# A change to a kernel

A Trainium2 kernel in raw Bass. Each change is traced through the code before it is run; then its result is given, and at the end why.

## The inputs

From the reference program:

~~~python
D_MODEL = 1024
BATCH = 1
SEQ = 512
DEPTH = 2
CHUNK = 64
N_A_LAYERS = DEPTH // 2
N_B_LAYERS = DEPTH - N_A_LAYERS
A_HEADS = 8
A_DQK = D_MODEL // 16
A_DV = D_MODEL // 8
A_QK = A_HEADS * A_DQK
A_V = A_HEADS * A_DV
A_IN = 2 * A_QK + 2 * A_V + 2 * A_HEADS
B_HEADS = 16
B_DH = D_MODEL // B_HEADS
B_DIM = B_HEADS * B_DH
LEFT_CHUNKS = 8
BAND = (LEFT_CHUNKS + 1) * CHUNK
MAX_REL = 256
N_REL = 2 * MAX_REL + 1
D_FF = -(-8 * D_MODEL // (3 * 256)) * 256
EPS = 1e-6
NEG_INIT = -1e30
DEPTH_2 = 1
HEAD_DIM = 64
DA_HEADS = 4
DA_QK = DA_HEADS * 2 * HEAD_DIM
DA_V = DA_HEADS * 2 * HEAD_DIM
NA_HEADS = 8
NA_W = NA_HEADS * HEAD_DIM
GRID_W = 64
NA_ROWS = 8
NA_COLS = 16
Q_BLOCK = 128
D_FF_2 = int(math.ceil(8 * D_MODEL / 3 / 256) * 256)
IN_COLS = 2 * DA_QK + DA_V + 3 * NA_W + 2 * D_MODEL
NEG = -1e30
_drawn_inputs = setup_inputs
def setup_inputs(seed=0):
    out = dict(first_inputs(seed))
    for name, value in second_inputs(seed + 1).items():
        if name != "x":
            out[name + "_2"] = value
    return out
def setup_inputs(seed=0):
    import zlib
    import numpy as np
    out = dict(_drawn_inputs(seed))
    spreads = {}
    factors = {'b_rel_bias': 3.807,
     'kv_norm_g': 3.245,
     'lambda_q1_2': 8.0,
     'subln_w_2': 3.631,
     'rpb_2': 4.007,
     'post_mix_w_2': 3.373,
     'pre_ffn_w_2': 3.435,
     'post_ffn_w_2': 4.84}
    for name, (base, spread) in spreads.items():
        noise = np.random.default_rng([zlib.crc32(name.encode()), seed]).standard_normal(out[name].shape)
        drawn = base * np.exp(spread * noise) if base else spread * noise
        out[name] = __import__('jax').numpy.asarray(drawn.astype(out[name].dtype))
    for name, factor in factors.items():
        out[name] = (out[name] * factor).astype(out[name].dtype)
    return out
~~~

## The kernel

This version passes the check below. Parts that the changes do not touch are left out, as marked.

~~~python
import math
from contextlib import ExitStack
import concourse.bass as bass
from concourse import mybir
F32 = mybir.dt.float32
F32R = mybir.dt.float32r
ACT = mybir.ActivationFunctionType
ALU = mybir.AluOpType
P = 128
S = 512
D = 1024
DT = D // P
TT = S // P
EPS = 1e-6
CHUNK = 64
A_HEADS, A_DQK, A_DV = 8, 64, 128
B_HEADS, DH = 16, 64
# ... lines 18 to 30 left out
GHEAD, BGATE2, SUBLN, NGAIN = 80, 88, 104, 105
# ... lines 32 to 36 left out
    def __init__(self, name, kind, blocks, kt=DT):
        self.name, self.kind, self.blocks, self.kt = name, kind, blocks, kt
def plan():
    st = {}
    def add(name, kind, blocks, kt=DT, squares=False):
# ... lines 42 to 47 left out
    for f in range(3):
# ... lines 49 to 66 left out
        for half, kt in enumerate(HALVES):
            add(f"up{f}{half}", "up", kt)
            add(f"down{f}{half}", "down", 8, kt=kt, squares=(half == 1))
    b = h = r = s = 0
    order = list(st.values())
    for x in order:
        assert x.blocks % 2 == 0 or x.blocks == 1
        x.b0, x.h0, x.r0, x.s0 = b, h, r, s
        b += x.blocks
# ... lines 76 to 82 stand in the diff
def weights_of(stage):
    return stage.kt * (P if stage.kind == "down" else 256)
class Stream:
    def __init__(self, st, names, rate):
        self.blocks = [(st[n], i) for n in names for i in range(st[n].blocks)]
        self.first = self.blocks[0][0].b0
        units = [(stage, i, u) for stage, i in self.blocks for u in range(stage.units)]
        assert sum(rate) == len(units), (sum(rate), len(units))
# ... lines 91 to 102 left out
        return next((s for s, e in enumerate(self.ended) if b in e), -1)
    def splits(self, step):
# ... lines 105 to 112 stand in the diff
C_RATE = [6] * 24 + [7] * 8 + [4] * 2
C_SCORE0, C_TURN0, C_INV0, C_HEAD0 = 2 * B_STEPS, 2 * B_STEPS, B_STEPS, B_HEADS // 2
# ... lines 115 to 118 left out
def build(nc, x, a_w_in, a_b_gate, a_g_head, a_w_out, b_w_q, b_rel_bias, b_w_o, kv_norm_g, w_kv,
# ... lines 120 to 127 left out
    with ExitStack() as ctx:
        def sem(name):
            return ctx.enter_context(nc.semaphore(name))
        def sb(name, shape, dt=F32):
            return ctx.enter_context(nc.sbuf_tensor(name, shape, dt))
        ident = sb("ident", [P, P])
        ones = sb("ones", [P, P])
        gains = sb("gains", [P, NGAIN + DT])
# ... lines 136 to 143 left out
        eps = sb("eps", [P, 2])
# ... lines 145 to 153 left out
        def at(name, kb, shape, dt=F32):
            return nc.alloc_sbuf_tensor_at(name, shape, dt, offset=region_base + int(kb * KB))
# ... lines 156 to 167 left out
        rpsrc = at("rpsrc", 54, [NA_HEADS * 15, 31])
        rppad = at("rppad", 55, [NA_HEADS * 15, RPW])
# ... lines 170 to 182 stand in the diff
        brow = at("brow", 74.5, [16, 1])
        ut = at("ut", 74.75, [P, TT, A_HEADS])
        gi = at("gi", 76, [16, S])
        gf = at("gf", 78, [A_HEADS, S])
        lf = at("lf", 80, [A_HEADS, S])
# ... lines 188 to 201 stand in the diff
        relb = at("relb", 40, [P, 2, 2, S])
        yh = at("yh", 0, [P, DT, S], F32R)
        yl = at("yl", 16, [P, DT, S], F32R)
        cva = at("cva", 16, [P, TT, 512])
        qkb = at("qkb", 24, [P, DT, S])
        cvb = at("cvb", 40, [P, TT, 512])
# ... lines 208 to 218 left out
        psum = ctx.enter_context(nc.psum_tensor("psum", [P, 8, S], F32))
# ... lines 220 to 224 left out
        block_out = sem("block_out")
# ... lines 226 to 235 left out
        tab_in, tab_step, tab_out = sem("tab_in"), sem("tab_step"), sem("tab_out")
        relb_in, relb_ready = [sem("relb_in0"), sem("relb_in1")], sem("relb_ready")
        q_hi, q_lo = sem("q_hi"), sem("q_lo")
        rpt_in, rpt_ready = [sem("rpt_in0"), sem("rpt_in1")], sem("rpt_ready")
        const = sem("const")
        gain_t, gain_out, gain_ready = sem("gain_t"), sem("gain_out"), sem("gain_ready")
        xt_done, xt_out = sem("xt_done"), sem("xt_out")
        wg_hi, wg_lo, g_done, g_step, g_act = sem("wg_hi"), sem("wg_lo"), sem("g_done"), sem("g_step"), sem("g_act")
# ... lines 244 to 254 stand in the diff
            sem(n) for n in ("d_sq", "d_ss", "d_ln", "d_rs", "d_full", "absd_ready", "absd_scaled"))
        post_scaled, rt_done, rt_out, post_ready, tok_rs, ot_done, ot_out, stored = (
            sem(n) for n in ("post_scaled", "rt_done", "rt_out", "post_ready", "tok_rs", "ot_done", "ot_out", "stored"))
# ... lines 258 to 260 left out
        a_stream = Stream(st, a_names, A_RATE)
# ... lines 262 to 276 left out
        def _(sp):
# ... lines 278 to 308 left out
            def load(s, name, j, par):
# ... lines 310 to 312 left out
                if s.kind == "merge":
                    c = (b - s.b0) * P
                    for w, r, k in ((w_in[0][:, 4096:5120], 0, DT), (w_branch_a[0], DT, 4), (w_branch_b[0], DT + 4, 4)):
                        dst = stage[:, par, r * P:(r + k) * P].rearrange("p (k n) -> p k n", k=k)
# ... lines 317 to 406 left out
        def _(pool):
# ... lines 408 to 422 left out
            for half in range(2):
                pool.wait_ge(const, 9 + half)
                m = namask[64 * half:64 * half + 64, 16:64]
                nc.gpsimd.affine_select(out=m, in_=m, compare_op=ALU.is_ge, fill=UP * NEG,
                                        base=GRID_W - 1 - 16 + NA_COLS // 2, pattern=[[-1, 48]],
                                        channel_multiplier=-1).then_inc(const, 1)
            for half in range(2):
                pool.wait_ge(const, 11 + half)
                m = namask[64 * half:64 * half + 64, 0:48]
                nc.gpsimd.affine_select(out=m, in_=m, compare_op=ALU.is_ge, fill=UP * NEG,
# ... lines 433 to 439 stand in the diff
                d = pt[:, a, t, 0:P]
                nc.gpsimd.affine_select(out=d, in_=d, compare_op=ALU.is_ge, fill=0.0, base=0,
                                        pattern=[[1, P]], channel_multiplier=-1).then_inc(a_mask, 1)
            pool.wait_ge(a_mask, A_HEADS * TT)
# ... lines 444 to 457 left out
        def _(act):
# ... lines 459 to 463 left out
            def part_hi(which, t, src):
                n, hi, lo, gain = SPLIT[which]
                nc.scalar.activation(hi[:, bass.ds(t, 1), :], src, ACT.Identity,
                                     scale=gains[:, bass.ds(t + gain, 1)]).then_inc(n_hi, 1)
            def outputs(name, b, i, par):
                two = st[name].kind != "down"
                act.wait_ge(block_out, b + 1)
                for a in range(2 if two else 1):
# ... lines 472 to 479 left out
                    if name == "down01":
                        nc.scalar.activation(x2h[:, bass.ds(t, 1), :], tile, ACT.Identity,
                                             scale=gains[:, bass.ds(t + MIX1, 1)]).then_inc(q_hi, 1)
                    nc.scalar.activation(work[:, buf:buf + 1, :], tile, ACT.Square).then_inc(tile_sq, 1)
                    if name == "down21":
                        nc.scalar.activation(post[:, bass.ds(t, 1), :], tile, ACT.Identity,
                                             scale=gains[:, bass.ds(t + POSTFFN, 1)]).then_inc(post_ready, 1)
                    if name == "down11":
                        nc.scalar.activation(work[:, 2 + par:3 + par, :], tile, ACT.Square,
                                             scale=gains[:, bass.ds(t + FINAL, 1)]).then_inc(tile_sq2, 1)
# ... lines 490 to 499 left out
            def merge_epilogue(j, par):
                act.wait_ge(m_in, j + 1)
                nc.scalar.activation(work[:, 2 * par, :], work[:, 2 * par, :], ACT.Sigmoid,
                                     bias=gains[:, bass.ds(j + BGATE2 + DT, 1)]).then_inc(m_sig, 1)
                nc.scalar.activation(za[:, bass.ds(j, 1), :], za[:, bass.ds(j, 1), :], ACT.Sigmoid,
                                     bias=gains[:, bass.ds(j + BGATE2, 1)]).then_inc(m_sig, 1)
# ... lines 506 to 533 left out
            def split_of(b):
                s = blocks[b]
# ... lines 536 to 550 stand in the diff
                act.wait_ge(g_step, 2)
                act.dma_start(gf[:, :], gi[A_HEADS:2 * A_HEADS, :]).then_inc(gf_in, 16)
# ... lines 553 to 555 left out
                act.wait_ge(const, 9)
                nc.scalar.copy(selr[:, :, :], sel[:, :, :]).then_inc(g_act, 1)
                act.wait_ge(g_step, 3)
                nc.scalar.activation(lf[:, :], lf[:, :], ACT.Exp, scale=-1.0).then_inc(g_act, 1)
                act.wait_ge(g_act, 2)
                nc.scalar.activation(lf[:, :], lf[:, :], ACT.Ln, bias=1.0).then_inc(g_act, 1)
# ... lines 562 to 617 stand in the diff
                        for b in a_stream.ended[s - 1]:
                            if blocks[b].kind == "gate":
                                gate_logarithm(b)
                linear("A_outB")
            def attention_b():
# ... lines 623 to 630 left out
                for s in range(B_STEPS + 2):
                    if s < B_STEPS:
                        n = (s % TT + 1) * P
                        for a in range(2):
# ... lines 635 to 637 left out
                            nc.scalar.activation(row, row, ACT.Exp, bias=rowmax[:, g:g + 1], scale=-1.0,
                                                 accum_out=rowsum[:, g:g + 1]).then_inc(s_exp, 1)
                    u = s - 1
                    if 0 <= u < B_STEPS:
                        p, qt = divmod(u, TT)
                        n = qt + 1
                        if qt == 0:
# ... lines 645 to 651 stand in the diff
                        act.wait_ge(pv_done, p + 1)
                        nc.scalar.copy(yh[:, p, :], psum[:, 7, :]).then_inc(y_hi, 1)
# ... lines 654 to 656 left out
            def root(k):
                act.wait_ge(norm_sum, k + 1)
                nc.scalar.activation(rs[:, :], psum[:, 4, :], ACT.Sqrt, bias=eps[:, 0:1]).then_inc(norm_root, 1)
# ... lines 660 to 676 left out
            def attention_c():
# ... lines 678 to 688 left out
                for s in range(C_STEPS + 2):
# ... lines 690 to 697 left out
                    head = n - 1
                    if 0 <= head < DA_HEADS and part == 2:
# ... lines 700 to 702 left out
                        nc.scalar.activation(ss[:, :], ss[:, :], ACT.Exp, scale=-0.5).then_inc(d_rs, 1)
                    if 0 <= head < DA_HEADS and part == 3:
                        act.wait_ge(d_full, head + 1)
                        nc.scalar.copy(yah[:, head, :], yaw[:, head, :]).then_inc(y_hi, 1)
                    u = s - 1
                    if 0 <= u < C_STEPS:
                        qt = u % TT
                        if qt == 0 and u:
# ... lines 711 to 717 stand in the diff
                        if head < DA_HEADS:
                            nc.scalar.activation(ss[:, :], psum[:, 7, :], ACT.Square).then_inc(d_sq, 1)
                        else:
                            nc.scalar.copy(ybh[:, head - DA_HEADS, :], psum[:, 7, :]).then_inc(y_hi, 1)
# ... lines 722 to 763 left out
            nc.scalar.activation(rst[:, :, :], psum[:, 4, 0:TT * 8].rearrange("p (t h) -> p t h", t=TT), ACT.Sqrt,
                                 bias=eps[:, 0:1]).then_inc(norm_root, 1)
        @block.vector
        def _(dve):
# ... lines 768 to 800 left out
            def epilogue(name, b, i, par):
                s = st[name]
                ps = psum[:, 2 * par:2 * par + 2, :]
                both = rs[:, :].unsqueeze(1).to_broadcast([P, 2, S])
                dve.wait_ge(mm_done, b + 1)
                if name[:3] in ("A_q", "A_k"):
                    t = 2 * int(name[3]) + 4 * "qk".index(name[2])
                    vec.tensor_tensor(qk[:, t:t + 2], ps, both, ALU.mult).then_inc(block_out, 1)
                elif name[:3] in ("C_q", "C_k"):
                    t = 2 * int(name[4]) + 4 * "qk".index(name[2])
                    dst = (qk if name[3] == "a" else qkb)[:, t:t + 2]
                    vec.tensor_tensor(dst, ps, both, ALU.mult).then_inc(block_out, 1)
                elif name[:3] == "C_v":
                    dve.wait_ge(rst_ready, 3)
                    c = int(name[4])
# ... lines 816 to 825 stand in the diff
                elif name[:3] in ("B_k", "B_q"):
                    c = int(name[3])
                    dst = bk[:, 2 * c:2 * c + 2] if name[2] == "k" else bq[:, 2 * (c % 2):2 * (c % 2) + 2]
                    vec.tensor_tensor(dst, ps, both, ALU.mult).then_inc(block_out, 1)
                elif s.kind == "partial":
                    vec.tensor_tensor(res[:, 2 * i:2 * i + 2, :], res[:, 2 * i:2 * i + 2, :], ps,
# ... lines 832 to 840 stand in the diff
                    vec.tensor_tensor(work[:, 2 + par, :], ps[:, 1, :], rs[:, :], ALU.mult).then_inc(block_out, 1)
# ... lines 842 to 904 left out
            def epilogue_of(b):
                s = blocks[b]
# ... lines 907 to 915 stand in the diff
                norm_scale(0)
                dve.wait_ge(g_done, 1)
                vec.tensor_tensor(gi[:, :], psum[0:16, 7, :], rs[0:16, :], ALU.mult).then_inc(g_step, 1)
                dve.wait_ge(g_step, 1)
                vec.tensor_scalar(gi[:, :], gi[:, :], brow[:, 0:1], None, ALU.add).then_inc(g_step, 1)
# ... lines 921 to 928 left out
                vec.tensor_tensor(lf[:, :], gf[:, :], lf[:, :], ALU.subtract).then_inc(g_step, 1)
                dve.wait_ge(g_step, 5)
                vec.tensor_tensor_scan(gb[:, :], ones[0:A_HEADS, 0:1].to_broadcast([A_HEADS, S]), lf[:, :], 0.0,
                                       ALU.mult, ALU.add).then_inc(g_step, 1)
                dve.wait_ge(g_step, 6)
                vec.tensor_tensor(gu[:, :], gi[0:A_HEADS, :], gb[:, :], ALU.subtract).then_inc(g_step, 1)
                dve.wait_ge(g_step, 7)
# ... lines 936 to 950 stand in the diff
                    p, j = divmod(s, A_PHASES)
# ... lines 952 to 961 left out
                    def probabilities(t):
                        for a in range(2):
                            g, n = 8 * p + 2 * t + a, S - t * P
                            c = 2 * P if t == 3 else 0
                            dve.wait_ge(a_s, 8 * p + 8 if t >= 2 else g + 1)
                            dve.wait_ge(a_mask, g + 1)
# ... lines 968 to 1006 stand in the diff
                split_of(first + 1)
# ... lines 1008 to 1011 left out
                for s in range(B_STEPS + 3):
                    p, qt = divmod(s, TT)
# ... lines 1014 to 1214 left out
        def _(pe):
            mm = nc.tensor.matmul
# ... lines 1217 to 1240 left out
            def multiply(name, b, par, first):
                s = st[name]
                pe.wait_ge(w_lo, b + 1)
                if not isinstance(b, int) or b >= 2:
                    pe.wait_ge(block_out, b - 1)
                if first:
                    sem_, count = ready(name)
# ... lines 1248 to 1254 stand in the diff
                            if first and t == 0:
                                pe.wait_ge(sem_, count + k + 1)
                            last = three(o, inh[:, k, t * P:(t + 1) * P], inl[:, k, t * P:(t + 1) * P],
                                         whp[:, k * 256:(k + 1) * 256], wlp[:, k * 256:(k + 1) * 256],
                                         k == 0, k == kt - 1)
                elif s.kind == "down":
                    for k in range(kt):
# ... lines 1262 to 1265 left out
                else:
                    order = [(a, k) for k in range(kt) for a in range(2)] if first else [
                        (a, k) for a in range(2) for k in range(kt)]
                    for a, k in order:
# ... lines 1270 to 1272 left out
                        last = three(psum[:, 2 * par + a, :], whp[:, c:c + P], wlp[:, c:c + P],
                                     inh[:, k, :], inl[:, k, :], k == 0, k == kt - 1)
                last.then_inc(mm_done, 1)
            def unit(s, i, u):
                b = s.b0 + i
                par = b % 2
                if u == 0:
                    pe.wait_ge(w_lo, b + 1)
# ... lines 1281 to 1287 stand in the diff
                        last = three(o, inh[:, k, t * P:(t + 1) * P], inl[:, k, t * P:(t + 1) * P],
                                     whp[:, k * 256:(k + 1) * 256], wlp[:, k * 256:(k + 1) * 256],
                                     k == 0, k == s.kt - 1)
                else:
                    a, k = divmod(u, s.kt)
                    if s.kind == "partial" and i == a == 0:
                        pe.wait_ge(a_lo if s.name == "A_outA" else y_lo, k + 1)
# ... lines 1295 to 1302 left out
            def attention_a():
# ... lines 1304 to 1306 left out
                turn_rs(0)
                multiply("A_v0", 2, 0, False)
# ... lines 1309 to 1316 stand in the diff
                    def scores(t):
                        g, n = 8 * p + 2 * t, S - t * P
                        c = 2 * P if t == 3 else 0
                        for a in range(2):
                            rows = slice(A_DQK * a, A_DQK * a + A_DQK)
                            mm(psum[:, 4 + a, c:c + n], qk[rows, 4 + p, t * P:(t + 1) * P], qk[rows, p, t * P:S],
                               start=True, stop=True).then_inc(a_s, 1)
# ... lines 1324 to 1371 stand in the diff
                first = st["B_k0"].b0
                multiply("B_k0", first, 0, True)
# ... lines 1374 to 1376 left out
                for s in range(B_STEPS + 2):
                    p, qt = divmod(s, TT)
                    if s < B_STEPS:
# ... lines 1380 to 1383 left out
                        for a in range(2):
                            rows = slice(DH * a, DH * a + DH)
                            mm(psum[:, 4 + a, 0:n], bq[rows, p % 4, qt * P:(qt + 1) * P], bk[rows, p, 0:n],
                               start=True, stop=True).then_inc(s_done, 1)
                    if qt == 1 and p >= 1:
                        pe.wait_ge(t_out, 8 * p)
                        pe.wait_ge(y_lo, p - 1)
                        if p % 2:
                            pe.wait_ge(block_out, st[f"B_v{p // 2}"].b0 + 1)
# ... lines 1393 to 1399 stand in the diff
                    if s == 1:
                        pe.wait_ge(rst_ready, 2)
# ... lines 1402 to 1412 left out
            def attention_c():
# ... lines 1414 to 1420 left out
                for s in range(C_STEPS + 2):
                    n, qt = divmod(s, TT)
                    head = n - 1
                    if s < C_STEPS:
# ... lines 1425 to 1429 left out
                        for a in range(2):
                            rows = slice(DH * a, DH * a + DH)
                            mm(psum[:, 4 + a, :], t[rows, n % 4, qt * P:(qt + 1) * P], t[rows, 4 + n % 4, :],
                               start=True, stop=True).then_inc(s_done, 1)
                    if head >= 0 and qt == 1:
                        pe.wait_ge(t_out, c_turns(TT * n))
                        pe.wait_ge(y_lo, C_HEAD0 + head)
# ... lines 1437 to 1448 stand in the diff
                        pe.wait_ge(d_sq, head + 1)
                        pe.wait_ge(t_out, c_turns(s - 1))
                        mm(psum[:, 6, :], ones[:, :], ss[:, :], start=True, stop=True).then_inc(d_ss, 1)
# ... lines 1452 to 1584 left out
~~~

## The check

Each version is built for the chip and then run in the instruction-level simulator with its race detector on. The run must end, and the outputs must be finite and agree with the reference within bounds. A version can fail by a data race, a semaphore race, a deadlock, NaN or inf, wrong values, a read of memory that it has not written, or a refusal by the build. The simulator fills memory that was never written with NaN and refuses most reads of bytes that still belong to an earlier tile.

## Change 1, to the kernel above

~~~diff
--- before.py
+++ after.py
@@ -76,7 +76,7 @@
         h += x.blocks if x.kind == "up" else 0
         r += DT if x.squares else 0
         s += DT if x.kind in ("residual", "down", "store") else 0
-        x.units = 16 if x.kind == "tokens" else 2 * x.kt
+        x.units = 16 if x.kind in ("tokens", "gate") else 2 * x.kt
     for x, y in zip(order, order[1:] + [None]):
         x.next = y
     return st
@@ -105,8 +105,8 @@
         last = self.first + len(self.blocks)
         return [b + 2 for b in ([self.first - 1] if step == -1 else self.ended[step] if step < len(self.ended) else [])
                 if b + 2 <= last]
-A_PAIRS, A_PHASES = A_HEADS // 2, 5
-A_RATE = [6, 9, 7, 7, 15, 7, 9, 7, 7, 16, 7, 9, 7, 7, 13, 6, 9, 7, 7, 14, 6, 5, 5]
+A_PAIRS, A_PHASES = A_HEADS // 2, 6
+A_RATE = [6, 7, 7, 7, 7, 10] * 4 + [9, 7]
 B_STEPS = 4 * B_HEADS // 2
 B_RATE = [8] * 6 + [6] * 16 + [5] * 10 + [7] * 2
 C_STEPS, DA_STEPS = 4 * (DA_HEADS + NA_HEADS // 2), 4 * DA_HEADS
@@ -170,13 +170,13 @@
         gload = at("gload", 72, [P, P])
         lrow = at("lrow", 75, [1, 4, DH])
         qk = at("qk", 0, [P, DT, S])
-        av = at("av", 16, [P, A_HEADS, TT, P])
-        og = at("og", 32, [P, DT, S])
-        ygh = at("ygh", 32, [P, DT, S], F32R)
+        av = at("av", 16, [P, A_HEADS, TT, A_DV + 1])
+        og = at("og", 32.5, [P, A_HEADS, TT, A_DV])
+        ygh = at("ygh", 32.5, [P, DT, S], F32R)
         ygl = at("ygl", 16, [P, DT, S], F32R)
-        pt = at("pt", 48, [P, 2, 4, S])
-        hs = at("hs", 64, [P, 2, S])
-        hq = at("hq", 68, [P, 2, S])
+        pt = at("pt", 48.5, [P, 2, 4, S])
+        hs = at("hs", 64.5, [P, 2 * TT, A_DV])
+        hq = at("hq", 68.5, [P, 2 * TT, A_DV])
         wg = at("wg", 73, [P, DT, 16])
         wgh = at("wgh", 73.5, [P, DT, 16], F32R)
         wgl = at("wgl", 74, [P, DT, 16], F32R)
@@ -188,14 +188,15 @@
         gb = at("gb", 82, [A_HEADS, S])
         gu = at("gu", 84, [A_HEADS, S])
         gm = at("gm", 86, [40, S])
-        gn = at("gn", 88, [40, S])
+        gn = at("gn", 88, [A_HEADS, S])
         sel = at("sel", 90, [40, A_HEADS, P])
         selr = at("selr", 94, [40, A_HEADS, P], F32R)
         gmx = at("gmx", 98, [40, S], F32R)
-        gnx = at("gnx", 100, [40, S], F32R)
-        efl = at("efl", 76, [P, 2, S])
-        dn = at("dn", 80, [P, 2, S])
-        otmp = at("otmp", 86, [P, 2, S])
+        emt = at("emt", 100, [P, A_HEADS, TT])
+        den = at("den", 100.25, [P, 2 * TT])
+        hss = at("hss", 100.5, [P, 2 * TT])
+        otmp = at("otmp", 80, [P, TT, 2 * P])
+        bpt = at("bpt", 48, [P, 2, 4, S])
         bk = at("bk", 0, [P, DT, S])
         bv = at("bv", 16, [P, DT, TT, P])
         bq = at("bq", 32, [P, 4, S])
@@ -244,11 +245,10 @@
         gf_in, u_t, u_ready = sem("gf_in"), sem("u_t"), sem("u_ready")
         lam_step, lam_exp, lam_mm = sem("lam_step"), sem("lam_exp"), sem("lam_mm")
         o_step, o_ready = sem("o_step"), sem("o_ready")
-        a_gn, a_floor, a_gm, a_s, a_d, a_mask, a_p = (
-            sem(n) for n in ("a_gn", "a_floor", "a_gm", "a_s", "a_d", "a_mask", "a_p"))
-        a_den, a_abs, a_max, a_lnd, a_r, a_hs, a_sq, a_ss, a_ln, a_t, a_f, a_y, a_hi, a_lo = (
-            sem(n) for n in ("a_den", "a_abs", "a_max", "a_lnd", "a_r", "a_hs", "a_sq", "a_ss", "a_ln", "a_t", "a_f",
-                             "a_y", "a_hi", "a_lo"))
+        a_gm, a_s, a_d, a_mask, a_p = (sem(n) for n in ("a_gm", "a_s", "a_d", "a_mask", "a_p"))
+        a_pv, a_abs, a_max, a_r, a_hs, a_sq, a_ss, a_ln, a_t, a_f, a_y, a_yt, a_hi, a_lo = (
+            sem(n) for n in ("a_pv", "a_abs", "a_max", "a_r", "a_hs", "a_sq", "a_ss", "a_ln", "a_t", "a_f",
+                             "a_y", "a_yt", "a_hi", "a_lo"))
         s_done, s_biased, s_exp, s_inv, s_prob = (sem(n) for n in ("s_done", "s_biased", "s_exp", "s_inv", "s_prob"))
         t_done, t_out, pv_done, y_hi, y_lo = (sem(n) for n in ("t_done", "t_out", "pv_done", "y_hi", "y_lo"))
         d_sq, d_ss, d_ln, d_rs, d_full, absd_ready, absd_scaled = (
@@ -433,7 +433,8 @@
                                         base=NA_COLS // 2 - 1 - (GRID_W - 1), pattern=[[1, 48]],
                                         channel_multiplier=1).then_inc(const, 1)
             nc.gpsimd.memset(gm[:, :], 0.0).then_inc(const, 1)
-            nc.gpsimd.memset(gn[:, :], 0.0).then_inc(const, 1)
+            pool.wait_ge(const, 14)
+            nc.gpsimd.memset(av[:, :, :, A_DV:A_DV + 1], 1.0).then_inc(const, 1)
             for g in range(A_HEADS * TT):
                 p, t, a = g // 8, g % 8 // 2, g % 2
                 pool.wait_ge(a_d, g + 1)
@@ -536,15 +537,16 @@
                 split(b // 2, b, b % 2, weights_of(s), merges_before(s, (b - s.b0) // 2))
             def gate_logarithm(b):
                 c = int(blocks[b].name[3])
-                z = og[:, 2 * c:2 * c + 2, :]
+                z = og[:, 2 * c:2 * c + 2].rearrange("p h t n -> p (h t n)")
+                tmp = otmp[:, :, :].rearrange("p t n -> p (t n)")
                 act.wait_ge(block_out, b + 1)
-                act.wait_ge(g_step, 11)
+                act.wait_ge(g_step, 10)
                 act.wait_ge(o_ready, c)
-                nc.scalar.activation(otmp[:, :, :], z, ACT.Abs).then_inc(o_step, 1)
+                nc.scalar.activation(tmp, z, ACT.Abs).then_inc(o_step, 1)
                 act.wait_ge(o_step, 3 * c + 1)
-                nc.scalar.activation(otmp[:, :, :], otmp[:, :, :], ACT.Exp, scale=-1.0).then_inc(o_step, 1)
+                nc.scalar.activation(tmp, tmp, ACT.Exp, scale=-1.0).then_inc(o_step, 1)
                 act.wait_ge(o_step, 3 * c + 2)
-                nc.scalar.activation(otmp[:, :, :], otmp[:, :, :], ACT.Ln, bias=1.0).then_inc(o_step, 1)
+                nc.scalar.activation(tmp, tmp, ACT.Ln, bias=1.0).then_inc(o_step, 1)
             def attention_a():
                 split_of(1)
                 root(0)
@@ -562,56 +564,46 @@
                 split_of(3)
                 act.wait_ge(g_step, 9)
                 nc.scalar.copy(gmx[:, :], gm[:, :]).then_inc(g_act, 1)
-                nc.scalar.copy(gnx[:, :], gn[:, :]).then_inc(g_act, 1)
                 act.wait_ge(u_t, 1)
-                nc.scalar.copy(ut[:, :, :], psum[:, 6, 0:TT * A_HEADS].rearrange("p (t h) -> p t h", t=TT)
-                               ).then_inc(u_ready, 1)
-                act.wait_ge(u_ready, 1)
+                turned = psum[:, 6, 0:2 * TT * A_HEADS].rearrange("p (w t h) -> p w t h", w=2, t=TT)
+                nc.scalar.copy(ut[:, :, :], turned[:, 0]).then_inc(u_ready, 1)
+                nc.scalar.activation(emt[:, :, :].rearrange("p h t -> p t h"), turned[:, 1], ACT.Exp).then_inc(u_ready, 1)
+                act.wait_ge(u_ready, 2)
                 for b in a_stream.splits(-1):
                     split_of(b)
                 for s in range(len(A_RATE)):
                     p, j = divmod(s, A_PHASES)
+                    if j == 0 and p >= 1:
+                        act.wait_ge(a_ss, p)
+                        nc.scalar.activation(hss[:, :], hss[:, :], ACT.Ln, bias=eps[:, 1:2]).then_inc(a_ln, 1)
+                        act.wait_ge(a_ln, p)
+                        nc.scalar.activation(hss[:, :], hss[:, :], ACT.Identity, scale=-0.5).then_inc(a_t, 1)
+                        act.wait_ge(a_t, p)
+                        act.wait_ge(o_ready, p)
+                        for i in range(2 * TT):
+                            nc.scalar.activation(hq[:, i, :], og[:, 2 * p - 2 + i // TT, i % TT, :], ACT.Exp,
+                                                 bias=hss[:, i:i + 1]).then_inc(a_f, 1)
                     if j == 0 and p < A_PAIRS:
-                        for a in range(2):
-                            act.wait_ge(a_gn, 2 * p + a + 1)
-                            if p >= 1:
-                                act.wait_ge(a_max, 2 * p)
-                            nc.scalar.activation(efl[:, a, :], psum[:, 6 + a, :], ACT.Exp).then_inc(a_floor, 1)
-                    if j == 0 and p >= 1:
-                        for a in range(2):
-                            e = 2 * p - 2 + a
-                            act.wait_ge(a_ss, e + 1)
-                            nc.scalar.activation(dn[:, a, :], psum[:, 5 - a, :], ACT.Ln, bias=eps[:, 1:2]).then_inc(a_ln, 1)
-                        for a in range(2):
-                            act.wait_ge(a_t, 2 * p - 1 + a)
-                            nc.scalar.activation(dn[:, a, :], dn[:, a, :], ACT.Exp).then_inc(a_f, 1)
-                    if j == 1 and p >= 1:
-                        for a in range(2):
-                            e = 2 * p - 2 + a
-                            act.wait_ge(a_y, e + 1)
-                            nc.scalar.copy(ygh[:, e, :], hs[:, a, :]).then_inc(a_hi, 1)
-                    if j == 1 and p < A_PAIRS:
                         if p >= 1:
-                            act.wait_ge(a_den, 2 * p)
+                            act.wait_ge(a_pv, p)
                         for t in range(TT):
                             for a in range(2):
                                 e = 2 * p + a
                                 act.wait_ge(a_gm, e + 1)
                                 nc.scalar.activation(pt[:, a, t, 0:S - t * P], psum[:, 6 + a, t * P:S], ACT.Exp,
                                                      bias=ut[:, t, e:e + 1], scale=-1.0).then_inc(a_d, 1)
-                    if j == 4:
+                    if j == 1 and p >= 1:
                         for a in range(2):
-                            e = 2 * p + a
-                            act.wait_ge(a_den, e + 1)
-                            nc.scalar.activation(dn[:, a, :], psum[:, 7 - 2 * a, :], ACT.Abs).then_inc(a_abs, 1)
-                            act.wait_ge(a_max, e + 1)
-                            nc.scalar.activation(dn[:, a, :], dn[:, a, :], ACT.Ln).then_inc(a_lnd, 1)
-                            act.wait_ge(a_lnd, e + 1)
-                            nc.scalar.activation(dn[:, a, :], dn[:, a, :], ACT.Exp, scale=-1.0).then_inc(a_r, 1)
-                            act.wait_ge(a_hs, e + 1)
-                            if e >= 2:
-                                act.wait_ge(a_ss, e - 1)
-                            nc.scalar.activation(hq[:, a, :], hs[:, a, :], ACT.Square).then_inc(a_sq, 1)
+                            e = 2 * p - 2 + a
+                            act.wait_ge(a_yt, e + 1)
+                            nc.scalar.activation(ygh[:, e, :], psum[:, 4 + a, :], ACT.Identity,
+                                                 scale=gains[:, GHEAD + e:GHEAD + e + 1]).then_inc(a_hi, 1)
+                    if j == 5:
+                        act.wait_ge(a_pv, p + 1)
+                        nc.scalar.activation(den[:, :].rearrange("p (b i) -> p b i", i=2),
+                                             psum[:, 4:8, A_DV:2 * A_DV + 2:A_DV + 1], ACT.Abs).then_inc(a_abs, 1)
+                        act.wait_ge(a_hs, p + 1)
+                        nc.scalar.activation(hq[:, :, :], hs[:, :, :], ACT.Square).then_inc(a_sq, 1)
                     for b in a_stream.splits(s):
                         split_of(b)
                     if s >= 1:
@@ -645,7 +637,7 @@
                             act.wait_ge(pv_done, p)
                         for a in range(2):
                             act.wait_ge(t_done, 2 * u + a + 1)
-                            nc.scalar.copy(pt[:, a, 0:n, qt * P:(qt + 1) * P],
+                            nc.scalar.copy(bpt[:, a, 0:n, qt * P:(qt + 1) * P],
                                            psum[:, 6, 0:n * P].rearrange("p (k q) -> p k q", q=P)).then_inc(t_out, 1)
                     if s % TT == 1 and s > TT:
                         p = s // TT - 1
@@ -711,7 +703,7 @@
                             act.wait_ge(pv_done, C_HEAD0 + u // TT)
                         for a in range(1 if u < DA_STEPS else 2):
                             act.wait_ge(t_done, c_turns(u) + a + 1)
-                            nc.scalar.copy(pt[:, a, :, qt * P:(qt + 1) * P],
+                            nc.scalar.copy(bpt[:, a, :, qt * P:(qt + 1) * P],
                                            psum[:, 6, :].rearrange("p (k q) -> p k q", q=P)).then_inc(t_out, 1)
                     if part == 1 and head >= 0:
                         act.wait_ge(pv_done, C_HEAD0 + head + 1)
@@ -816,10 +808,11 @@
                     dst = (cva if name[3] == "a" else cvb)[:, :, c * 256:c * 256 + 256]
                     vec.tensor_tensor(dst, ps.rearrange("p a (t n) -> p (a t) n", n=256),
                                       rst[:, :, 0:1].to_broadcast([P, TT, 256]), ALU.mult).then_inc(block_out, 1)
-                elif name[:3] in ("A_v", "B_v"):
+                elif name[:3] in ("A_v", "B_v") or s.kind == "gate":
                     dve.wait_ge(rst_ready, 1 + "AB".index(name[0]))
                     c = int(name[3])
-                    dst = (av if name[0] == "A" else bv)[:, 2 * c:2 * c + 2].rearrange("p c t n -> p t c n")
+                    dst = {"A_v": av[:, :, :, 0:P], "A_o": og, "B_v": bv}[name[:3]]
+                    dst = dst[:, 2 * c:2 * c + 2].rearrange("p c t n -> p t c n")
                     vec.tensor_tensor(dst, ps.rearrange("p a (t c n) -> p (a t) c n", c=2, n=P),
                                       rst[:, :, 0:1].unsqueeze(2).to_broadcast([P, TT, 2, P]), ALU.mult
                                       ).then_inc(block_out, 1)
@@ -832,9 +825,6 @@
                                       ALU.add).then_inc(block_out, 1)
                 elif s.kind == "copy":
                     vec.tensor_tensor(za[:, 2 * i:2 * i + 2, :], ps, both, ALU.mult).then_inc(block_out, 1)
-                elif s.kind == "gate":
-                    c = int(name[3])
-                    vec.tensor_tensor(og[:, 2 * c:2 * c + 2, :], ps, both, ALU.mult).then_inc(block_out, 1)
                 elif s.kind == "up":
                     t = s.h0 + i
                     vec.tensor_tensor(work[:, 0, :], ps[:, 0, :], rs[:, :], ALU.mult).then_inc(h_in, 1)
@@ -907,9 +897,9 @@
                 epilogue(s.name, b, b - s.b0, b % 2)
             def gate_finish(b):
                 c = int(blocks[b].name[3])
-                z = og[:, 2 * c:2 * c + 2, :]
+                z = og[:, 2 * c:2 * c + 2].rearrange("p h t n -> p (h t n)")
                 dve.wait_ge(o_step, 3 * c + 3)
-                vec.scalar_tensor_tensor(out=z, in0=z, scalar=0.0, in1=otmp[:, :, :],
+                vec.scalar_tensor_tensor(out=z, in0=z, scalar=0.0, in1=otmp[:, :, :].rearrange("p t n -> p (t n)"),
                                          op0=ALU.min, op1=ALU.subtract).then_inc(o_ready, 1)
             def attention_a():
                 split_of(1)
@@ -936,15 +926,12 @@
                 dve.wait_ge(const, 15)
                 vec.tensor_tensor_scan(gm[0:A_HEADS, :], gu[:, :], gu[:, :], NEG, ALU.max, ALU.max).then_inc(g_step, 1)
                 dve.wait_ge(g_step, 8)
-                vec.scalar_tensor_tensor(out=gn[0:A_HEADS, :], in0=gb[:, :], scalar=-1.0, in1=gm[0:A_HEADS, :],
+                vec.scalar_tensor_tensor(out=gn[:, :], in0=gb[:, :], scalar=-1.0, in1=gm[0:A_HEADS, :],
                                          op0=ALU.mult, op1=ALU.subtract).then_inc(g_step, 1)
                 epilogue_of(1)
                 split_of(3)
                 dve.wait_ge(g_act, 4)
                 vec.tensor_tensor(gmx[32:32 + A_HEADS, :], gm[0:A_HEADS, :], gmx[0:A_HEADS, :].bitcast(F32),
-                                  ALU.subtract).then_inc(g_step, 1)
-                dve.wait_ge(g_act, 5)
-                vec.tensor_tensor(gnx[32:32 + A_HEADS, :], gn[0:A_HEADS, :], gnx[0:A_HEADS, :].bitcast(F32),
                                   ALU.subtract).then_inc(g_step, 1)
                 epilogue_of(2)
                 for s in range(len(A_RATE) + 1):
@@ -968,39 +955,37 @@
                             row = pt[:, a, t, 0:n]
                             vec.scalar_tensor_tensor(out=row, in0=psum[:, 4 + a, c:c + n], scalar=SCALE, in1=row,
                                                      op0=ALU.mult, op1=ALU.mult).then_inc(a_p, 1)
-                    if j == 0 and p >= 1:
-                        dve.wait_ge(o_ready, p)
-                        for a in range(2):
-                            e = 2 * p - 2 + a
-                            dve.wait_ge(a_ln, e + 1)
-                            vec.scalar_tensor_tensor(out=dn[:, a, :], in0=dn[:, a, :], scalar=-0.5, in1=og[:, e, :],
-                                                     op0=ALU.mult, op1=ALU.add).then_inc(a_t, 1)
                     if j == 1 and p >= 1:
                         for a in range(2):
                             e = 2 * p - 2 + a
                             dve.wait_ge(a_hi, e + 1)
-                            vec.tensor_tensor(ygl[:, e, :], hs[:, a, :], ygh[:, e, :].bitcast(F32),
-                                              ALU.subtract).then_inc(a_lo, 1)
-                    if p < A_PAIRS and j in (2, 3):
-                        for t in ((), (), (1,), (2, 3))[j]:
+                            vec.scalar_tensor_tensor(out=ygl[:, e, :], in0=psum[:, 4 + a, :],
+                                                     scalar=gains[:, GHEAD + e:GHEAD + e + 1],
+                                                     in1=ygh[:, e, :].bitcast(F32),
+                                                     op0=ALU.mult, op1=ALU.subtract).then_inc(a_lo, 1)
+                    if p < A_PAIRS and j in (3, 4):
+                        for t in ((1,), (2, 3))[j - 3]:
                             probabilities(t)
                     blocks_of_phase()
                     if j == 0 and p >= 1:
-                        for a in range(2):
-                            e = 2 * p - 2 + a
-                            dve.wait_ge(a_f, e + 1)
-                            vec.scalar_tensor_tensor(out=hs[:, a, :], in0=hs[:, a, :],
-                                                     scalar=gains[:, GHEAD + e:GHEAD + e + 1], in1=dn[:, a, :],
-                                                     op0=ALU.mult, op1=ALU.mult).then_inc(a_y, 1)
-                    if p < A_PAIRS and j == 1:
+                        dve.wait_ge(a_f, 2 * TT * p)
+                        vec.tensor_tensor(hs[:, :, :], hs[:, :, :], hq[:, :, :], ALU.mult).then_inc(a_y, 1)
+                    if p < A_PAIRS and j == 2:
                         probabilities(0)
-                    if j == 4:
-                        for a in range(2):
-                            e = 2 * p + a
-                            dve.wait_ge(a_abs, e + 1)
-                            vec.tensor_tensor(dn[:, a, :], dn[:, a, :], efl[:, a, :], ALU.max).then_inc(a_max, 1)
-                            dve.wait_ge(a_r, e + 1)
-                            vec.tensor_tensor(hs[:, a, :], psum[:, 6 - 2 * a, :], dn[:, a, :], ALU.mult).then_inc(a_hs, 1)
+                    if j == 5:
+                        dve.wait_ge(a_abs, p + 1)
+                        vec.tensor_tensor(den[:, :].rearrange("p (h t) -> p h t", t=TT),
+                                          den[:, :].rearrange("p (h t) -> p h t", t=TT), emt[:, 2 * p:2 * p + 2, :],
+                                          ALU.max).then_inc(a_max, 1)
+                        dve.wait_ge(a_max, p + 1)
+                        vec.reciprocal(den[:, :], den[:, :]).then_inc(a_r, 1)
+                        dve.wait_ge(a_r, p + 1)
+                        numer = psum[:, 4:8, 0:2 * A_DV + 2].rearrange("p b (i n) -> p b i n", i=2)[:, :, :, 0:A_DV]
+                        vec.tensor_tensor(hs[:, :, :].rearrange("p (b i) n -> p b i n", i=2), numer,
+                                          den[:, :].rearrange("p (b i) -> p b i", i=2).unsqueeze(3)
+                                          .to_broadcast([P, 4, 2, A_DV]), ALU.mult).then_inc(a_hs, 1)
+                        dve.wait_ge(a_sq, p + 1)
+                        vec.tensor_reduce(hss[:, :], hq[:, :, :], mybir.AxisListType.X, ALU.add).then_inc(a_ss, 1)
                 linear("A_outB")
             def attention_b():
                 first = st["B_k0"].b0
@@ -1248,7 +1233,7 @@
                 inh, inl = inputs(name)
                 kt = s.kt
                 whp, wlp = wh[:, par], wl[:, par]
-                if s.kind == "tokens":
+                if s.kind in ("tokens", "gate"):
                     for t in range(TT):
                         o = psum[:, 2 * par + t // 2, 256 * (t % 2):256 * (t % 2) + 256]
                         for k in range(kt):
@@ -1281,7 +1266,7 @@
                     pe.wait_ge(block_out, b - 1)
                 inh, inl = inputs(s.name)
                 whp, wlp = wh[:, par], wl[:, par]
-                if s.kind == "tokens":
+                if s.kind in ("tokens", "gate"):
                     t, half_k = divmod(u, 4)
                     o = psum[:, 2 * par + t // 2, 256 * (t % 2):256 * (t % 2) + 256]
                     for k in (2 * half_k, 2 * half_k + 1):
@@ -1309,8 +1294,12 @@
                 pe.wait_ge(g_step, 7)
                 pe.wait_ge(rst_ready, 1)
                 for t in range(TT):
-                    last = nc.tensor.transpose(psum[:, 6, t * A_HEADS:(t + 1) * A_HEADS], gu[:, t * P:(t + 1) * P],
-                                               ident[0:A_HEADS, 0:A_HEADS])
+                    nc.tensor.transpose(psum[:, 6, t * A_HEADS:(t + 1) * A_HEADS], gu[:, t * P:(t + 1) * P],
+                                        ident[0:A_HEADS, 0:A_HEADS])
+                pe.wait_ge(g_step, 9)
+                for t in range(TT, 2 * TT):
+                    last = nc.tensor.transpose(psum[:, 6, t * A_HEADS:(t + 1) * A_HEADS],
+                                               gn[:, (t - TT) * P:(t - TT + 1) * P], ident[0:A_HEADS, 0:A_HEADS])
                 last.then_inc(u_t, 1)
                 for s in range(len(A_RATE)):
                     p, j = divmod(s, A_PHASES)
@@ -1324,48 +1313,44 @@
                     if p < A_PAIRS:
                         if j == 0:
                             if p == 0:
-                                pe.wait_ge(g_step, 11)
-                                pe.wait_ge(g_act, 5)
-                                pe.wait_ge(u_ready, 1)
+                                pe.wait_ge(g_step, 10)
+                                pe.wait_ge(u_ready, 2)
                             else:
-                                pe.wait_ge(a_hs, 2 * p - 1)
-                                pe.wait_ge(a_abs, 2 * p)
-                            for a in range(2):
-                                mm(psum[:, 6 + a, :], selr[:, 2 * p + a, :], gnx[:, :], start=True, stop=True
-                                   ).then_inc(a_gn, 1)
-                        if j == 1:
-                            pe.wait_ge(a_floor, 2 * p + 2)
+                                pe.wait_ge(a_hs, p)
                             for a in range(2):
                                 mm(psum[:, 6 + a, :], selr[:, 2 * p + a, :], gmx[:, :], start=True, stop=True
                                    ).then_inc(a_gm, 1)
+                        if j == 2:
                             if p % 2 == 0:
                                 pe.wait_ge(block_out, st[f"A_k{p // 2}"].b0 + 1)
                             if p >= 1:
-                                pe.wait_ge(a_ln, 2 * p)
+                                pe.wait_ge(a_lo, 2 * p)
                             scores(0)
-                        if j == 2:
+                        if j == 3:
                             pe.wait_ge(a_p, 8 * p + 2)
                             scores(1)
-                        if j == 3:
+                        if j == 4:
                             pe.wait_ge(a_p, 8 * p + 4)
                             scores(2)
                             scores(3)
-                        if j == 4:
+                        if j == 5:
                             pe.wait_ge(a_p, 8 * p + 8)
                             pe.wait_ge(block_out, st[f"A_v{p}"].b0 + 1)
                             for a in range(2):
-                                for t in range(TT):
-                                    mm(psum[:, 6 - 2 * a, t * P:S], av[:, 2 * p + a, t, :], pt[:, a, t, 0:S - t * P],
-                                       start=(t == 0), stop=(t == TT - 1))
-                                for t in range(TT):
-                                    last = mm(psum[:, 7 - 2 * a, t * P:S], ones[:, :], pt[:, a, t, 0:S - t * P],
-                                              start=(t == 0), stop=(t == TT - 1))
-                                last.then_inc(a_den, 1)
-                    if j == 0 and p >= 1:
-                        pe.wait_ge(a_abs, 2 * p)
+                                for i in range(TT):
+                                    c = (A_DV + 1) * (i % 2)
+                                    for t in range(i + 1):
+                                        last = mm(psum[:, 4 + 2 * a + i // 2, c:c + A_DV + 1],
+                                                  pt[:, a, t, (i - t) * P:(i - t + 1) * P], av[:, 2 * p + a, t, :],
+                                                  start=(t == 0), stop=(t == i))
+                            last.then_inc(a_pv, 1)
+                    if j == 1 and p >= 1:
+                        pe.wait_ge(a_y, p)
                         for a in range(2):
-                            pe.wait_ge(a_sq, 2 * p - 1 + a)
-                            mm(psum[:, 5 - a, :], ones[:, :], hq[:, a, :], start=True, stop=True).then_inc(a_ss, 1)
+                            for i in range(TT):
+                                last = nc.tensor.transpose(psum[:, 4 + a, i * P:(i + 1) * P], hs[:, TT * a + i, :],
+                                                           ident[:, :])
+                            last.then_inc(a_yt, 1)
                     units_of(a_stream, s, 0, 1)
                 linear("A_outB")
             def attention_b():
@@ -1393,7 +1378,7 @@
                         for k in range(TT):
                             for a in range(2):
                                 last = mm(psum[DH * a:DH * a + DH, 7, k * P:S], bv[:, p - 1, k, DH * a:DH * a + DH],
-                                          pt[:, a, k, k * P:S], start=(k == 0), stop=(k == TT - 1))
+                                          bpt[:, a, k, k * P:S], start=(k == 0), stop=(k == TT - 1))
                         last.then_inc(pv_done, 1)
                     units_of(b_stream, s, 0, 3)
                     u = s - 1
@@ -1437,12 +1422,12 @@
                         pe.wait_ge(block_out, st["C_v" + ("a0", "a1", "b0", "b1")[head // 2]].b0 + 1)
                         for k in range(TT):
                             if head < DA_HEADS:
-                                last = mm(psum[:, 7, :], cva[:, k, head * P:(head + 1) * P], pt[:, 0, k, :],
+                                last = mm(psum[:, 7, :], cva[:, k, head * P:(head + 1) * P], bpt[:, 0, k, :],
                                           start=(k == 0), stop=(k == TT - 1))
                             else:
                                 for a in range(2):
                                     c = (head - DA_HEADS) * P + DH * a
-                                    last = mm(psum[DH * a:DH * a + DH, 7, :], cvb[:, k, c:c + DH], pt[:, a, k, :],
+                                    last = mm(psum[DH * a:DH * a + DH, 7, :], cvb[:, k, c:c + DH], bpt[:, a, k, :],
                                               start=(k == 0), stop=(k == TT - 1))
                         last.then_inc(pv_done, 1)
                     if 0 <= head < DA_HEADS and qt == 2:
~~~

### Trace

1. The diff, in order.
- `units` for "gate" is fixed at 16. `A_PHASES` is 6, with a new `A_RATE`.
- `av` gets 129-wide rows. `og`, `ygh`, `pt`, `hs`, `hq` move by 0.5 KB, and `og`, `hs`, `hq` become token-major.
- `gn` shrinks. `gnx`, `efl`, `dn` go. `emt`, `den`, `hss` are new, `otmp` is at 80, `bpt` at 48.
- The a_* semaphores are renamed.
- Pool sets `av`'s ones column.
- ScalarE: gate logarithm on flat views, `emt`, reordered phases, `bpt`.
- VectorE: gate epilogue by token, new normalisation, `g_step` ends at 10.
- TensorE: gate multiplied as tokens, `gn` transposed, probabilities stationary in PV, output turned back, `bpt`.

2. Does the rate sum fit? Old: 44+46+43+43+16 = 192. New: 4*44+16 = 192. A gate block was 2*8 = 16 units and stays 16. The assert holds.

3. Layout. `av` is 8*4*129*4 = 16512 B, so it spans 16 to 32.125 KB; `og` spans 32.5-48.5, `pt` 48.5-64.5, `hs` to 68.5, `hq` to 72.5, `wg` from 73. `hq` touches `gload` (72-72.5), a setup buffer; the first `hq` write is at step 5, after gains are in use. `emt` ends at 100.125, `den` at 100.28, `hss` starts at 100.5, all below the old `gnx` end of 102.

4. Does `ygl` destroy a later head of `av`? `ygl[e]` ends at 2048(e+1). At p=1 that is 4096 while head 2 starts at 4128; at p=3 it is 12288 against head 6 at 12384. Only used heads are overwritten. `ygh[e]` lies exactly on `og[e]` (2 KB each), whose reads precede `a_f`, then `a_y`, `a_yt`, `a_hi`.

5. Ones column: who writes it? Pool, after `pool.wait_ge(const, 14)`, raises const to 15. Selects give 10 to 13, `gm` 14, `av` 15, so VectorE's `dve.wait_ge(const, 15)` still covers `gm`. VectorE writes only `av[:, :, :, 0:P]`. TensorE's PV follows VectorE work done after const 15. Whether a setup buffer occupies 16-32 KB at that moment is in lines left out; nothing printed shows one.

6. Gate counts. `g_act`: selr 1, Exp 2, Ln 3, gmx 4. `g_step` 9 is `gn`, 10 the low part of `gmx`. TensorE waits 9 before transposing `gn` into bank 6, columns 32-63, and `u_ready` 2 before overwriting bank 6. `otmp` at 80-84 covers `lf` and `gb`, last read by `g_step` 9; `gate_logarithm` waits 10. `gn` and `gu` stay untouched.

7. Do the stream blocks end in time? Cumulative units: 6,13,20,27,34,44 | 50,57,64,71,78,88 | 94,101,108,115,122,132 | 138,145,152. Sixteen-unit blocks end at steps 2,4,6,8,11,13,15,17,19. In the old table they ended at 2,4,5,7,9,10,12,14,16. The old needs bound positions: gate 0 is block 1; gate 1 and v1 within block 4; q1/k1 within block 6; gate 2 and v2 within block 7. New needs: gate 0 by step 4 (gets 2), v1 by 10 (8), k1 by 13 (13), v2 by 16 (15). At step 14 VectorE runs `blocks_of_phase()` before `probabilities(0)`, so the k1 epilogue is not behind scores. All meet.

8. `A_outA` waits `a_lo, k + 1` on block 0. Were it one 8-deep block at unit 176, step 24's nine units would want `a_lo` 8, which step 25 makes: a deadlock. Is that its shape? Its epilogue adds into `res[:, 2 * i:2 * i + 2]` with i local, and the second part follows in `A_outB`, so it is a split over heads with four output blocks. The stream has nine projection blocks left (2 of q/k, 3 of v, 4 gates), 144 units; 192-144 = 48 = 4*2*6, so kt is 6 and it starts at unit 144. That is step 19 (k=0), then step 20 (k up to 5), needing `a_lo` 6. VectorE makes it at step 19, and step 20's `scores(0)` already waits `a_lo, 2 * p` = 6. The suspected cycle is absent.

9. PV at j=5. `a_p` 8p+8 covers scores; its mask chain covers ScalarE's reads of banks 6-7. Bank 4+2a+i//2 takes columns 0-128, then 129-257. The second `start=True` clears bits, but the first group is complete; the Trainium skill's PSUM page says bits are cleared, not data. Tile t, slice i-t is key t against query i, and t runs to i: causal and correct.

10. Normalisation. `A_DV:2 * A_DV + 2:A_DV + 1` gives columns 128 and 257; index 4a+i matches `(h t)` and `emt[:, 2p:2p+2]`. `numer` views [P,4,2,128], one PSUM input. `a_abs`, `a_max`, `a_r`, `a_hs`, `a_sq`, `a_ss` each rise once per pair. ScalarE squares after `a_hs` p+1 while VectorE waits `a_sq` p+1: no circle. `a_f` rises 8 per pair, matching `2 * TT * p`. Same-engine reads are waited: `a_ln`, `a_t`, `a_max`, `a_r`; the VectorE page says the drain alone would not do.

11. Reuse for p=1 (steps 6, 7, 8). TensorE's gm to banks 6-7 waits `a_hs` 1. `pt` rewrite waits `a_pv` 1. Transposes into banks 4-5 wait `a_y` 1; ScalarE reads after `a_yt`, VectorE after `a_hi`; scores wait `a_lo` 2. `hs` is rewritten at step 11, after VectorE passed `a_hi`, behind the transposes. `den` is rewritten after ScalarE's j=0 waits on `a_ss` 1, behind `a_hs`. Tail: steps 24 and 25 are j=0 and 1 of p=4; VectorE's step 26 is j=2, guarded.

12. Arithmetic: exp(logsig(z) - 0.5 ln(ss+eps)) times hs equals the old form; the per-channel gain is applied after the transpose, where channels are partitions. The gate epilogue scales by `rst` per token. The dict key "A_o" needs gates of that prefix; names are left out.

13. `bpt` at 48 overlaps `ygh` for 0.5 KB; its first write waits `t_done`, issued by TensorE after `A_outB`, and matmuls complete in order.

14. Forecast: no fault found. The riskiest new access is the ones-column memset at 16-32 KB during setup, ordered to readers by const 15; earlier owners are unseen. Second is the stream timing, closed by `a_lo` 6 at step 19. A pass is expected.

Verdict before the run: it passes the check (chance of passing: 77 in 100).

### Result

The version passed the check. It also gave the right result on a Trainium2 chip.

## Why change 1 passed

A near version failed with a data race:

~~~text
RaceCondition: Serialization hazard (Pool instruction with Q7 core 0 writing SBUF partitions 64-79 then Pool instruction with Q7 core 4 writing SBUF partitions 64-79): the earlier instruction is Pool instruction #18 and engine Pool is only synchronized with Pool instructions through #17 when the current instruction issues; two Q7 cores both reading, or both writing, the same 16 SBUF partitions at the same time can corrupt data and hang the Pool engine (seen on trn2 hardware). Make the Pool engine wait for the earlier instruction's completion before it issues the current one.
Earlier instruction:
[cut]
~~~

From that version to this one:

~~~diff
--- before.py
+++ after.py
@@ -434,4 +434,5 @@
                                         channel_multiplier=1).then_inc(const, 1)
             nc.gpsimd.memset(gm[:, :], 0.0).then_inc(const, 1)
+            pool.wait_ge(const, 14)
             nc.gpsimd.memset(av[:, :, :, A_DV:A_DV + 1], 1.0).then_inc(const, 1)
             for g in range(A_HEADS * TT):
~~~

The place most easily broken is the Pool queue at setup. The second `namask` select loop ends with `namask[64 * half:64 * half + 64, 0:48]` at `half` = 1. Its operand starts at partition 64, so Q7 core 0 writes partitions 64-79. The new `nc.gpsimd.memset(av[:, :, :, A_DV:A_DV + 1], 1.0)` starts at partition 0 and spans 128, so core 4 writes 64-79.

The `gm` memset between them covers only partitions 0-39 and waits for nothing. Without `pool.wait_ge(const, 14)`, the near version was refused: core 0, then core 4, on 64-79, with instruction #18 outside what Pool had waited for. The message's visible part names no operands; #18 is likely that last select.

The selects raise `const` to 13 and `gm` to 14, so waiting for 14 completes both before the `av` memset issues. The deciding rule, two cores both reading, or both writing, the same 16 partitions, comes from the message. The GPSIMD page separately says consecutive Pool instructions are no barrier between cores.

Before the change, the second memset was `gn`, 40 partitions from start 0. It never reached 64-79, which protected it without a wait. The later selects on `pt` start at 0 and span all 128, as `av` does, so they keep the same core map.

The trace in hindsight. The forecast was right. Step 5 came nearest: it quoted `pool.wait_ge(const, 14)` and counted selects 10 to 13, `gm` 14, `av` 15. It used the count only for VectorE's and TensorE's readers and never asked which Q7 cores write partitions 64-79, the hazard that the near version met.

Step 7's needed positions, step 8's `kt` of 6, step 12's "A_o" prefix and step 5's earlier owners of 16-32 KB rested on left-out lines. The pass and the correct chip result settle, for this version, that the stream does not deadlock, the key resolves and the ones column reaches its readers intact. Step 8's exact `kt` stays an inference.

To carry over. When a Pool memset is added or widened after a Pool instruction whose operand starts at another partition, map each operand's Q7 cores from its own start and check that a completion wait or an explicit drain separates any two different cores that both write the same 16 partitions.
